# A change to a kernel

A Trainium2 kernel in raw Bass. Each change is traced through the code before it is run; then its result is given, and at the end why.

## The inputs

From the reference program:

~~~python
D_MODEL = 1024
BATCH = 1
SEQ = 128
DEPTH = 2
DEC_BATCH = 1
DEC_SEQ = 256
PAST_LEN = 128
GRID_W = 64
Q_BLOCK = 128
EPS = 1e-6
ROPE_THETA = 10000.0
N_EVEN = (DEPTH + 1) // 2
N_ODD = DEPTH // 2
N_MOD = 6
HY_DIM = D_MODEL // 2
HY_ORDER = 2
FILT_EMB = 33
FILT_BANDS = (FILT_EMB - 1) // 2
FILT_HIDDEN = 64
HY_MIN_DECAY = math.log(1e-2) / 1.5
HY_MAX_DECAY = math.log(1e-2) / 0.3
GQA_HEADS = 8
GQA_KV_HEADS = 2
GQA_HEAD_DIM = 64
GQA_Q = GQA_HEADS * GQA_HEAD_DIM
GQA_KV = GQA_KV_HEADS * GQA_HEAD_DIM
EVEN_IN = (HY_ORDER + 1) * HY_DIM + GQA_Q + 2 * GQA_KV
EVEN_OUT = HY_DIM + GQA_Q
MLA_HEADS = 16
MLA_NOPE_DIM = 64
MLA_ROPE_DIM = 32
MLA_QK_DIM = MLA_NOPE_DIM + MLA_ROPE_DIM
MLA_V_DIM = 64
MLA_Q_RANK = 256
MLA_KV_RANK = 128
ODD_IN = MLA_Q_RANK + MLA_KV_RANK + MLA_ROPE_DIM
ODD_OUT = MLA_HEADS * MLA_V_DIM
N_EXPERTS = 16
N_GROUPS = 4
EXPERTS_PER_GROUP = N_EXPERTS // N_GROUPS
TOP_K = 2
D_EXPERT = 256
~~~

The reference program's inputs, by name, type and shape:

~~~text
x_prompt: float32 [1, 128, 1024]
x_sample: float32 [1, 256, 1024]
cache_gqa_k: float32 [1, 1, 128, 2, 64]
cache_gqa_v: float32 [1, 1, 128, 2, 64]
cache_mla_ckv: float32 [1, 1, 128, 128]
cache_mla_krope: float32 [1, 1, 128, 32]
c: float32 [1, 1024]
c_ctx: float32 [1024]
norm_mix: float32 [2, 1024]
norm_ffn: float32 [2, 1024]
w_mod: float32 [2, 1024, 6144]
b_mod: float32 [2, 6144]
ev_w_in: float32 [1, 1024, 2304]
ev_conv_w: float32 [1, 3, 1536]
ev_conv_b: float32 [1, 1536]
ev_filt_w1: float32 [1, 33, 64]
ev_filt_b1: float32 [1, 64]
ev_filt_w2: float32 [1, 64, 64]
ev_filt_b2: float32 [1, 64]
ev_filt_w3: float32 [1, 64, 2048]
ev_filt_b3: float32 [1, 2048]
ev_filt_freq: float32 [1, 64]
ev_hy_bias: float32 [1, 2, 512]
ev_q_norm: float32 [1, 64]
ev_k_norm: float32 [1, 64]
ev_w_out: float32 [1, 1024, 1024]
od_w_in: float32 [1, 1024, 416]
od_q_lora_norm: float32 [1, 256]
od_kv_lora_norm: float32 [1, 128]
od_w_uq: float32 [1, 256, 1536]
od_w_ukv: float32 [1, 128, 2048]
od_q_norm: float32 [1, 96]
od_k_norm: float32 [1, 96]
od_w_out: float32 [1, 1024, 1024]
router_w: float32 [1024, 16]
router_bias: float32 [16]
moe_w_gate: float32 [2, 16, 1024, 256]
moe_w_up: float32 [2, 16, 1024, 256]
moe_w_down: float32 [2, 16, 256, 1024]
~~~

## The kernel

This version passes the check below. Parts that the changes do not touch are left out, as marked.

~~~python
import math
from contextlib import ExitStack
import numpy as np
import concourse.bass as bass
from concourse import mybir
F32 = mybir.dt.float32
F32R = mybir.dt.float32r
ALU = mybir.AluOpType
ACT = mybir.ActivationFunctionType
AXX = mybir.AxisListType.X
P = 128
D = 1024
KT = D // P
NPR, NSA, PAST = 128, 256, 128
T = NPR + NSA
NT = T // P
GRP = [0, 1, 1]
EPS = 1e-6
HY = D // 2
NCH = HY // P
HID, EMB = 64, 33
QH, KVH, HD = 8, 2, 64
MH, NOPE, ROPE, VD = 16, 64, 32, 64
QK = NOPE + ROPE
QR, KVR = 256, 128
ODD_IN = QR + KVR + ROPE
HG = 4
# ... lines 28 to 34 left out
TWO_PI_C = float(2 * math.pi - TWO_PI_A - TWO_PI_B)
# ... lines 36 to 41 stand in the diff
def shape_constants():
# ... lines 43 to 46 left out
    sel = np.zeros((P, 2, P))
# ... lines 48 to 60 left out
    cp, sp = odd_dft(NPR)
# ... lines 62 to 77 left out
        half, npair = width // 2, width // 4
# ... lines 79 to 93 left out
        self.turn = 0
        self.jobs = {}
    def stage(self, name, count, banks=None):
        out = []
        for i in range(count):
            if banks is None:
                b = self.turn
                self.turn = (self.turn + 1) % 8
            else:
                b = banks[i % len(banks)]
            out.append((b, self.uses[b]))
            self.uses[b] += 1
        self.jobs[name] = out
    def __getitem__(self, key):
        return self.jobs[key[0]][key[1]]
def build_step(nc, d, o):
    y_prompt, y_sample, st_k, st_v, st_ckv, st_kr = o
    units_gqa = [(t, h) for t in range(NT) for h in range(QH)]
    units_mla = [(t, h) for t in range(NT) for h in range(HG)]
    NHG = MH // HG
# ... lines 114 to 143 stand in the diff
    B.stage("x1tok", NT)
# ... lines 145 to 149 left out
    B.stage("kT", KVH)
# ... lines 151 to 158 stand in the diff
    B.stage("um", NT)
    B.stage("cT", NT + 1)
    for g in range(NHG):
# ... lines 162 to 164 left out
        B.stage(f"mkT{g}", NT + 1)
# ... lines 166 to 213 stand in the diff
        def sb(name, *shape):
            return ctx.enter_context(nc.sbuf_tensor(name, list(shape), F32))
        def sem(name):
            return ctx.enter_context(nc.semaphore(name))
        x = sb("x", P, NT, D)
        hT = sb("hT", P, KT, T)
        xn = sb("xn", P, NT, D)
        gb = sb("gb", P, 2, D)
        modrow = sb("modrow", P, 512)
        ident = sb("ident", P, P)
        rowsel = sb("rowsel", P, 2, P)
        chunksel = sb("chunksel", 24, 24, 2)
        bmod = sb("bmod", 24, 512)
        condraw = sb("condraw", P, 2, KT)
        condT = sb("condT", P, KT, 32)
        modT = sb("modT", P, 2, 6, KT, 2)
# ... lines 230 to 237 left out
        statA = sb("statA", P, 2, 40)
# ... lines 239 to 251 left out
        parts = ctx.enter_context(nc.sbuf_tensor("parts", [P, 17792], F32R))
# ... lines 253 to 257 left out
        before, slots, onesr = (scratch_e[:, P * i:P * (i + 1)] for i in range(3))
# ... lines 259 to 263 left out
        def view(off, *shape, parts=P):
            n = int(np.prod(shape))
            v = arena[0:parts, off:off + n]
            if len(shape) == 2:
                return v.rearrange("p (a b) -> p a b", b=shape[1])
            if len(shape) == 3:
                return v.rearrange("p (a b c) -> p a b c", b=shape[1], c=shape[2])
            if len(shape) == 4:
                return v.rearrange("p (a b c e) -> p a b c e", b=shape[1], c=shape[2], e=shape[3])
            return v
        H = view(0, 2, 2, NT, HY)
# ... lines 275 to 280 left out
        decay = view(9216, NT, HY)
        w3 = view(13312, 4, HY, parts=HID + 1)
# ... lines 283 to 293 left out
        hybias = gb[:, :, 0:HY]
# ... lines 295 to 304 left out
        um = view(0, NT, ODD_IN)
        cT = view(1248, 3, T)
# ... lines 307 to 315 stand in the diff
        q4T = view(7104, NT, HG, P, parts=QK)
        k4T = view(8640, HG, NT + 1, P, parts=QK)
        mprobs = view(10688, 2, T)
        mprobsT = view(11456, 2, 3, P)
# ... lines 320 to 336 stand in the diff
        moda_ready = sem("moda_ready")
        squares = sem("squares")
        meansq = sem("meansq")
        rootsq = sem("rootsq")
        xn_ready = sem("xn_ready")
        sin_arg, sin_done = sem("sin_arg"), sem("sin_done")
        filt_ready, esq_ready, eroot, escale_ready = sem("filt_ready"), sem("esq_ready"), sem("eroot"), sem("escale_ready")
# ... lines 344 to 381 left out
        def filled_wait(eng, stage, i=0):
            b, n = B[stage, i]
            eng.wait_ge(filled[b], n + 1)
            return ps[b]
        def drained_wait(eng, stage, i=0):
            b, n = B[stage, i]
            eng.wait_ge(drained[b], n + 1)
        def drain_inc(ins, stage, i=0):
            ins.then_inc(drained[B[stage, i][0]], 1)
        consts_loaded = {}
# ... lines 392 to 398 stand in the diff
        @block.sync
        def _(sp):
            def send(i, src, shape, wait):
                if wait is not None:
                    sp.wait_ge(piece_used, wait)
                sp.dma_start(ring_view(i, shape), src).then_inc(piece_full[i % RING], 16)
# ... lines 405 to 430 left out
            for entry in pieces:
                if entry is None:
                    send_experts(l)
                    l += 1
# ... lines 435 to 440 stand in the diff
                    send(i, *entry, i - RING + 1 if i >= RING else None)
                i += 1
        @block.gpsimd
        def _(pool):
            pool.memset(condT[:, :, :], 0.0).then_inc(cond_zero, 1)
# ... lines 446 to 487 left out
        def _(pe):
            def claim(stage, i=0):
                b, n = B[stage, i]
                if n:
                    pe.wait_ge(drained[b], n)
                return ps[b]
            def fill_inc(ins, stage, i=0):
                ins.then_inc(filled[B[stage, i][0]], 1)
            def weights(name, shape):
                i = at[name]
                pe.wait_ge(piece_full[i % RING], 16 * (i // RING + 1))
                return ring_view(i, shape)
            due = [0, piece_used]
            def piece_end(count=1):
                due[0] += count
            def product(out, lhsT, rhs, **kw):
                mm = pe.matmul(out, lhsT, rhs, **kw)
                if due[0]:
                    mm.then_inc(due[1], due[0])
                    due[:] = [0, piece_used]
                return mm
            def turn(out, src):
                mm = pe.transpose(out, src, ident[:, :])
                if due[0]:
# ... lines 512 to 549 stand in the diff
                    pe.wait_ge(xn_ready, (2 * l + which) * NT + t + 1)
                    for q in range(2):
                        bank = claim(stage, 2 * t + q)
                        for j in range(4):
                            mm = turn(bank[:, j * P:(j + 1) * P], xn[:, t, 4 * q + j::KT])
                        fill_inc(mm, stage, 2 * t + q)
# ... lines 556 to 571 left out
            def attention(tag, units, heads_n, lhs_q, rhs_k, v_of):
# ... lines 573 to 578 left out
                for i in range(n + 3):
# ... lines 580 to 593 left out
                    if i >= 3:
# ... lines 595 to 604 left out
                        if h == heads_n - 1:
# ... lines 606 to 611 stand in the diff
                    pe.wait_ge(drained[b], n)
                for i in range(6):
                    drained_wait(pe, f"htok{l}", i)
# ... lines 615 to 708 left out
                pe.wait_ge(aux_read[l], nb + 1)
# ... lines 710 to 716 stand in the diff
                bank = claim(f"router{l}")
# ... lines 718 to 722 left out
                for t in range(NT):
                    for q in range(2):
                        bank = claim(f"htok{l}", 2 * t + q)
# ... lines 726 to 732 stand in the diff
                product(bank[:, 0:12], before, sml[:, 5, 0:12], start=True, stop=False)
# ... lines 734 to 741 stand in the diff
            mm = pe.transpose(bank[:, 0:48], convraw, ident[0:48, 0:48])
            fill_inc(mm, "convT")
            loaded(pe, in_filt)
# ... lines 745 to 754 stand in the diff
                for t in range(NT):
                    for r in range(2):
# ... lines 757 to 762 stand in the diff
                        pe.wait_ge(esq_ready, od * NT + t + 1)
# ... lines 764 to 769 stand in the diff
                    bank = claim(f"spec{od}", r)
                    mm = product(bank[:, :], dftp[:, r, :], filt[:, 0, r, :], start=True, stop=True)
                    fill_inc(mm, f"spec{od}", r)
                for ft in range(2):
                    for r in range(2):
                        bank = claim(f"spec{od}", 2 + 2 * ft + r)
                        for k in range(2):
# ... lines 777 to 784 stand in the diff
# ... lines 785 to 870 left out
            def gqa_v(t, h):
                c0 = (QH + KVH) * HD + (h // 4) * HD
# ... lines 873 to 877 left out
            for t in range(NT):
                drained_wait(pe, "gO", t)
                bank = claim("goT", t)
# ... lines 881 to 887 stand in the diff
                drained_wait(pe, "goT", t)
# ... lines 889 to 891 left out
            for i in range(6):
                drained_wait(pe, "hT1.0", i)
# ... lines 894 to 907 left out
            for t in range(NT + 1):
                bank = claim("cT", t)
                srcs = [ckv_c] if t == NT else [um[:, t, c * P:(c + 1) * P] for c in range(3)]
                for c, src in enumerate(srcs):
                    mm = turn(bank[:, c * P:(c + 1) * P], src)
# ... lines 913 to 934 stand in the diff
                    for h in range(HG):
# ... lines 936 to 949 left out
            for g in range(NHG):
                for t in range(NT):
                    drained_wait(pe, f"mO{g}", t)
            for t in range(NT):
                for q in range(2):
                    bank = claim("moT", 2 * t + q)
# ... lines 956 to 962 stand in the diff
            moe(1)
        @block.scalar
        def _(act):
# ... lines 966 to 969 left out
            load(act, in_filt, filtc[:, 0:1], d["ev_filt_b1"].rearrange("a n -> n a"))
# ... lines 971 to 981 stand in the diff
            load(act, in_mod, bmod[:, :], d["b_mod"].rearrange("l (c n) -> (l c) n", n=512))
            for l in range(2):
# ... lines 984 to 989 stand in the diff
            load(act, in_x, x[:, 1:NT, :], d["x_sample"][0].rearrange("(t p) n -> p t n", p=P))
            loaded(act, in_cond)
            act.wait_ge(cond_zero, 1)
            for c in range(2):
                act.activation(condT[:, :, c], condraw[:, c, :], ACT.Silu).then_inc(cond_ready, 1)
            def copy_out(stage, i, dst, src, **kw):
                filled_wait(act, stage, i)
# ... lines 997 to 1012 stand in the diff
                for t in range(NT):
                    ins = act.activation(xn[:, t, :], x[:, t, :], ACT.Square, accum_out=ssq[:, s, t:t + 1])
                ins.then_inc(squares, 1)
# ... lines 1016 to 1022 stand in the diff
                    bank = filled_wait(act, f"hT{l}.{which}", i)
                    for j in range(4):
                        k = 4 * q + j
                        ins = act.activation(hT[:, k, t * P:(t + 1) * P], bank[:, j * P:(j + 1) * P], ACT.Identity,
                                             bias=modT[:, l, sh, k, GRP[t]:GRP[t] + 1],
                                             scale=modA[:, l, which, k, GRP[t]:GRP[t] + 1])
                    drain_inc(ins, f"hT{l}.{which}", i)
            def attention(tag, units):
# ... lines 1031 to 1033 left out
                for i, (t, h) in enumerate(units):
                    nk = P if t == 0 else T
                    act.wait_ge(negmax_ready, first + i + 1)
                    if i >= 2:
                        filled_wait(act, PT, i - 2)
                    bank = bank_of(S, i)
# ... lines 1040 to 1045 stand in the diff
                    act.wait_ge(gather_full[l], count)
                    act.activation(hTs[:, 0, 4 * half:4 * half + 4, :].rearrange("p a b -> p (a b)"), ps[6 + half][:, :],
                                   ACT.Copy).then_inc(hts_hi[l], 1)
# ... lines 1049 to 1068 left out
                with act.Fori(0, nb) as b:
                    for e in range(1, EPG + 1):
# ... lines 1071 to 1073 left out
                        if e == EPG:
                            act.wait_ge(y_full[l], b + 1)
                            for half in range(2):
                                ins = act.activation(ysb[:, 0, half * 512:half * 512 + 512], ps[half][:, :], ACT.Copy)
# ... lines 1078 to 1087 left out
                        else:
                            high(b, "C", e)
# ... lines 1090 to 1115 stand in the diff
                    copy_out("qkv", i, qkv[:, t, q * 256:(q + 1) * 256], bank_of("qkv", i)[:, 0:256])
            act.wait_ge(qvar, 1)
            act.activation(statA[:, 1, 0:30], statA[:, 0, 0:30], ACT.Sqrt).then_inc(qroot, 1)
            act.wait_ge(conv_copied, 1)
            for m in range(3 * NCH):
                bank = filled_wait(act, "uT", m)
# ... lines 1122 to 1130 left out
            for g in range(KVH):
                copy_out("kT", g, kT[:, g, :, :].rearrange("p a b -> p (a b)"), bank_of("kT", g)[0:HD, :])
# ... lines 1133 to 1139 stand in the diff
            for t in range(NT):
                copy_out("um", t, um[:, t, :], bank_of("um", t)[:, 0:ODD_IN])
# ... lines 1142 to 1148 stand in the diff
            for t in range(NT + 1):
# ... lines 1150 to 1153 left out
            for g in range(NHG):
# ... lines 1155 to 1162 left out
                act.activation(statA[:, 1, 0:28], statA[:, 0, 0:28], ACT.Sqrt).then_inc(qroot, 1)
# ... lines 1164 to 1167 left out
                attention(str(g), units_mla)
# ... lines 1169 to 1175 stand in the diff
            def settle():
# ... lines 1177 to 1193 stand in the diff
            def norm(s):
                dve.wait_ge(squares, s + 1)
                dve.tensor_scalar(ssq[:, s, :], ssq[:, s, :], 1.0 / D, EPS, ALU.mult, ALU.add).then_inc(meansq, 1)
                dve.wait_ge(rootsq, s + 1)
                dve.reciprocal(ssq[:, s, :], ssq[:, s, :])
                settle()
                for t in range(NT):
                    dve.tensor_scalar(xn[:, t, :], x[:, t, :], ssq[:, s, t:t + 1], None, ALU.mult).then_inc(xn_ready, 1)
            def modulate(l, which):
                settle()
                sh = 0 if which == 0 else 3
                for i in range(1, 6, 2):
                    t, q = i // 2, i % 2
                    bank = filled_wait(dve, f"hT{l}.{which}", i)
                    for j in range(4):
                        k = 4 * q + j
                        ins = dve.tensor_scalar(hT[:, k, t * P:(t + 1) * P], bank[:, j * P:(j + 1) * P],
                                                modA[:, l, which, k, GRP[t]:GRP[t] + 1],
                                                modT[:, l, sh, k, GRP[t]:GRP[t] + 1], ALU.mult, ALU.add)
                    drain_inc(ins, f"hT{l}.{which}", i)
            def attention(tag, units, heads, o_dst):
# ... lines 1215 to 1218 left out
                for i in range(n + 3):
                    if 2 <= i <= n + 1:
# ... lines 1221 to 1224 left out
                        if j >= 2:
                            tj, hj = units[j - 2]
                            if hj == heads - 1:
                                filled_wait(dve, O, tj)
                            else:
                                dve.wait_ge(pv_done, pvs + tj * (heads - 1) + hj + 1)
                        drain_inc(dve.tensor_copy(pT[:, j % 2, :, :].rearrange("p a b -> p (a b)")[:, 0:nk], bank[:, 0:nk]), PT, j)
                    if i < n:
                        t, h = units[i]
# ... lines 1234 to 1239 stand in the diff
                        settle()
                        bank = filled_wait(dve, O, t)
                        ins = dve.tensor_tensor(o_dst(t), bank[:, 0:heads * HD].rearrange("p (h e) -> p h e", e=HD),
                                                rinv[:, 0:heads].unsqueeze(2).broadcast_to([P, heads, HD]), ALU.mult)
                        drain_inc(ins, O, t)
# ... lines 1245 to 1367 left out
            def experts(l):
# ... lines 1369 to 1412 left out
                with dve.Fori(0, nb) as b:
# ... lines 1414 to 1444 left out
                    back_table()
# ... lines 1446 to 1458 stand in the diff
            for e in range(NE):
                dve.memset(rank_e[:, e:e + 1], float(NE - e))
            bank = filled_wait(dve, "convT")
            ins = dve.tensor_copy(convT[:, :, :], bank[:, 0:48].rearrange("p (a b) -> p a b", b=3 * NCH))
            drain_inc(ins, "convT")
# ... lines 1464 to 1466 left out
            for i in range(2):
# ... lines 1468 to 1473 left out
                for part in (TWO_PI_A, TWO_PI_B, TWO_PI_C):
                    settle()
# ... lines 1476 to 1481 stand in the diff
                        bank = filled_wait(dve, f"filt3.{od}", 2 * t + r)
                        drain_inc(dve.tensor_tensor(filt[:, t, r, :], bank[:, :], decay[:, t, :], ALU.mult), f"filt3.{od}", 2 * t + r)
# ... lines 1484 to 1491 left out
                    dve.tensor_tensor(sqs[:, t, :], filt[:, t, 1, :], filt[:, t, 1, :], ALU.mult)
# ... lines 1493 to 1498 stand in the diff
                    dve.drain().then_inc(eroot, 1)
                for g in range(2):
# ... lines 1501 to 1506 stand in the diff
                    ins = dve.tensor_tensor(H[:, od, r, ft, :], bank[:, :], esc[:, GRP[ft], :], ALU.mult)
                    drain_inc(ins, f"spec{od}", i)
                settle()
# ... lines 1510 to 1519 stand in the diff
            for t in range(NT):
                for q in range(3):
                    drained_wait(dve, "qkv", q * NT + t)
# ... lines 1523 to 1644 left out
~~~

## The check

Each version is built for the chip and then run in the instruction-level simulator with its race detector on. The run must end, and the outputs must be finite and agree with the reference within bounds. A version can fail by a data race, a semaphore race, a deadlock, NaN or inf, wrong values, a read of memory that it has not written, or a refusal by the build. The simulator fills memory that was never written with NaN and refuses most reads of bytes that still belong to an earlier tile.

## Change 1, to the kernel above

~~~diff
--- before.py
+++ after.py
@@ -36,6 +36,18 @@
 ROUNDER = 1.5 * 2.0**23
 SIN_MAX = 3.1415925
 SH1, SC1, G1, SH2, SC2, G2 = range(6)
+def halves(*vectors):
+    return [(l, v, half) for l, v in vectors for half in range(2)]
+CHUNKS = {
+    "start": halves((0, SH1), (0, SC1)),
+    "gqa": halves((0, G1), (0, SH2), (0, SC2), (1, SH1), (1, SC1)),
+    "ffn0": halves((0, G2)),
+    "mla": halves((1, G1), (1, SH2), (1, SC2)),
+    "ffn1": halves((1, G2)),
+}
+MODA_ORDER = [(0, 0), (0, 1), (1, 0), (1, 1)]
+GQA_AT = [3 + 2 * i for i in range(len(CHUNKS["gqa"]) + 1)]
+MLA_AT = [(i // 2, 3 + 5 * (i % 2)) for i in range(len(CHUNKS["mla"]) + 1)]
 def order(kind, e):
     return 3 * e + {"A": 0, "B": 1, "C": 5}[kind]
 FIRST_PIECES = (("A", 0), ("B", 0), ("A", 1), ("B", 1), ("C", 0))
@@ -114,30 +126,40 @@
     B = Banks()
     BANK_S, BANK_PT, BANK_O, BANK_M = [0, 1], [2, 3], [4, 5], [6, 7]
     SCATTER_BANKS = (6, 7, 0, 1, 4, 6)
-    def mod_stage(l, vectors):
-        for v in vectors:
-            for half in range(2):
-                B.stage(f"mod{l}.{v}.{half}", 1)
-                B.stage(f"modsel{l}.{v}.{half}", 2 if v in (G1, G2) else 1)
+    def mod_stage(where, i, banks=None):
+        chunks = CHUNKS[where]
+        if i < len(chunks):
+            l, v, half = chunks[i]
+            B.stage(f"mod{l}.{v}.{half}", 1, banks and [banks[i % 2]])
+        if 1 <= i <= len(chunks):
+            l, v, half = chunks[i - 1]
+            turn = banks and [banks[(i - 1) % 2], banks[i % 2]]
+            B.stage(f"modsel{l}.{v}.{half}", 2 if v in (G1, G2) else 1, turn)
     def moe_stage(l):
-        mod_stage(l, (SH2, SC2))
         B.stage(f"hT{l}.1", 6)
         B.stage(f"router{l}", 1)
         B.stage(f"htok{l}", 6)
-        mod_stage(l, (G2,))
+        for i in range(len(CHUNKS[f"ffn{l}"]) + 1):
+            mod_stage(f"ffn{l}", i)
         B.stage(f"rank{l}", 1)
-        if l == 0:
-            mod_stage(1, (SH1, SC1))
         B.jobs[f"moe{l}"] = list(B.uses)
     B.stage("convT", 1)
     B.stage("filt1", 1)
+    mod_stage("start", 0)
     B.stage("filt2", 1)
+    mod_stage("start", 1)
     for od in range(2):
         B.stage(f"filt3.{od}", 2 * NT)
+        if od == 0:
+            mod_stage("start", 2)
+        else:
+            B.stage("hT0.0", 6)
         B.stage(f"energy{od}", 2)
+        if od == 0:
+            mod_stage("start", 3)
         B.stage(f"spec{od}", 2 * NT)
-    mod_stage(0, (SH1, SC1))
-    B.stage("hT0.0", 6)
+        if od == 0:
+            mod_stage("start", 4)
     B.stage("qkv", 3 * NT)
     B.stage("uT", 3 * NCH)
     B.stage("vtok", NT)
@@ -151,8 +173,9 @@
     B.stage("gS", len(units_gqa), BANK_S)
     B.stage("gPT", len(units_gqa), BANK_PT)
     B.stage("gO", NT, BANK_O)
+    for i in range(len(GQA_AT)):
+        mod_stage("gqa", i, BANK_M)
     B.stage("goT", NT)
-    mod_stage(0, (G1,))
     B.stage("out0", 2 * NT)
     moe_stage(0)
     B.stage("hT1.0", 6)
@@ -166,48 +189,41 @@
         B.stage(f"mS{g}", len(units_mla), BANK_S)
         B.stage(f"mPT{g}", len(units_mla), BANK_PT)
         B.stage(f"mO{g}", NT, BANK_O)
+    for i in range(len(MLA_AT)):
+        mod_stage("mla", i, BANK_M)
     B.stage("moT", 2 * NT)
-    mod_stage(1, (G1,))
     B.stage("out1", 2 * NT)
     moe_stage(1)
     pieces, at = [], {}
     def piece(name, src, *shape):
         at[name] = len([q for q in pieces if q is not None])
         pieces.append((src, shape))
-    def mod_pieces(l, vectors):
-        for v in vectors:
-            for half in range(2):
-                c0 = v * D + half * 512
-                for kh in range(2):
-                    w = d["w_mod"][l].rearrange("(p j) n -> p j n", j=KT)
-                    piece(f"mod{l}.{v}.{half}.{kh}", w[:, 4 * kh:4 * kh + 4, c0:c0 + 512], 4, 512)
+    def mod_pieces(where):
+        for l, v, half in CHUNKS[where]:
+            c0 = v * D + half * 512
+            for kh in range(2):
+                w = d["w_mod"][l].rearrange("(p j) n -> p j n", j=KT)
+                piece(f"mod{l}.{v}.{half}.{kh}", w[:, 4 * kh:4 * kh + 4, c0:c0 + 512], 4, 512)
     def out_pieces(l, w):
         w = w.rearrange("(j p) n -> p j n", p=P)
         for half in range(2):
             for kh in range(2):
                 piece(f"out{l}.{half}.{kh}", w[:, 4 * kh:4 * kh + 4, half * 512:half * 512 + 512], 4, 512)
     def moe_pieces(l):
-        mod_pieces(l, (SH2, SC2))
-        mod_pieces(l, (G2,))
-        if l == 0:
-            mod_pieces(1, (SH1, SC1))
+        mod_pieces(f"ffn{l}")
         pieces.append(None)
         at[f"moe{l}"] = len([q for q in pieces if q is not None])
-    mod_pieces(0, (SH1, SC1))
+    mod_pieces("start")
     ev_in = d["ev_w_in"][0].rearrange("(p j) n -> p j n", j=KT)
     for q in (6, 7, 8, 0, 1, 2, 3, 4, 5):
         piece(f"in0.{q}", ev_in[:, :, 256 * q:256 * q + 256], KT, 256)
-    mod_pieces(0, (G1,))
+    mod_pieces("gqa")
     out_pieces(0, d["ev_w_out"][0])
     moe_pieces(0)
     od_in = d["od_w_in"][0].rearrange("(p j) n -> p j n", j=KT)
     for kh in range(2):
         piece(f"in1.{kh}", od_in[:, 4 * kh:4 * kh + 4, :], 4, ODD_IN)
-    w_uq = d["od_w_uq"][0].rearrange("(j p) n -> p j n", p=P)
-    for j in range(2):
-        piece(f"uq{j}", w_uq[:, j:j + 1, :], 1, MH * QK)
-    piece("ukv", d["od_w_ukv"][0].rearrange("(j p) n -> p j n", j=1), 1, MH * (NOPE + VD))
-    mod_pieces(1, (G1,))
+    mod_pieces("mla")
     out_pieces(1, d["od_w_out"][0])
     moe_pieces(1)
     with ExitStack() as ctx:
@@ -307,9 +323,11 @@
         cvT = view(2400, P)
         ckv_c = view(14100, KVR)
         kr_c = view(14228, ROPE)
-        lgain = view(14260, QR + KVR)
-        mgain = view(14644, 2, QK)
-        ropem = view(14836, 2, 2, ROPE)
+        lgain = view(2528, QR + KVR)
+        mgain = view(2912, 2, QK)
+        ropem = view(14260, 2, 2, ROPE)
+        w_q = view(14388, 2, MH * QK)
+        w_kv = view(17460, MH * (NOPE + VD))
         q4 = view(3392, NT, HG, QK)
         k4 = view(4544, NT + 1, HG, QK)
         v4 = view(6080, NT + 1, HG, VD)
@@ -320,17 +338,21 @@
         msq = view(12224, NT + 1, HG, QK)
         mrb = view(13760, 2, HG, ROPE)
         mtok = xn
-        junk = view(12300, 2 * NT, QR)
+        junk = view(12300, NT, QR + KVR)
         htok = xn
         gtmp = hT[:, :, :].rearrange("p a b -> p (a b)").rearrange("p (a b) -> p a b", b=512)
+        other_row = {"start": hT[:, :, :].rearrange("p a b -> p (a b)")[:, 0:512], "gqa": view(6144, 512),
+                     "ffn0": view(6144, 512), "mla": view(19508, 512), "ffn1": view(6144, 512)}
+        def modrow_of(where, i):
+            return modrow[:, :] if i % 2 == 0 else other_row[where]
         ps = [ctx.enter_context(nc.psum_tensor(f"ps{b}", [P, 512], F32)) for b in range(8)]
         filled = [sem(f"filled{b}") for b in range(8)]
         drained = [sem(f"drained{b}") for b in range(8)]
         piece_full = [sem(f"piece_full{s}") for s in range(RING)]
         piece_used = sem("piece_used")
         ring_free = sem("ring_free")
-        in_cond, in_x, in_mod, in_filt, in_dft, in_conv, in_attn, in_mla = (
-            sem(n) for n in ("in_cond", "in_x", "in_mod", "in_filt", "in_dft", "in_conv", "in_attn", "in_mla"))
+        in_cond, in_x, in_mod, in_filt, in_filt3, in_dft, in_conv, in_attn, in_mla, in_mla_w = (
+            sem(n) for n in ("in_cond", "in_x", "in_mod", "in_filt", "in_filt3", "in_dft", "in_conv", "in_attn", "in_mla", "in_mla_w"))
         cond_zero, cond_ready = sem("cond_zero"), sem("cond_ready")
         ones_set = sem("ones_set")
         modrow_used = sem("modrow_used")
@@ -392,7 +414,7 @@
         def load(eng, s, dst, src):
             eng.dma_start(dst, src).then_inc(s, 16)
             consts_loaded[s.name] = consts_loaded.get(s.name, 0) + 16
-        LOADS = {"in_cond": 2, "in_x": 2, "in_mod": 9, "in_filt": 11, "in_dft": 2, "in_conv": 2, "in_attn": 6, "in_mla": 7}
+        LOADS = {"in_cond": 2, "in_x": 2, "in_mod": 9, "in_filt": 6, "in_filt3": 5, "in_mla_w": 3, "in_dft": 2, "in_conv": 2, "in_attn": 6, "in_mla": 7}
         def loaded(eng, s):
             eng.wait_ge(s, 16 * LOADS[s.name])
         block = ctx.enter_context(nc.Block())
@@ -435,6 +457,10 @@
                     continue
                 if l == 1 and i == at["moe0"]:
                     sp.wait_ge(ring_free, 1)
+                if l == 1 and i == at["moe0"] + 2:
+                    for j in range(2):
+                        load(sp, in_mla_w, w_q[:, j, :], d["od_w_uq"][0, j * P:(j + 1) * P, :])
+                    load(sp, in_mla_w, w_kv, d["od_w_ukv"][0])
                 if l == 1 and i - at["moe0"] < RING:
                     send(i, *entry, None)
                 else:
@@ -512,38 +538,38 @@
                     mm.then_inc(due[1], due[0])
                     due[:] = [0, piece_used]
                 return mm
-            def mod_vectors(l, vectors):
-                for v in vectors:
-                    for half in range(2):
-                        name = f"mod{l}.{v}.{half}"
-                        bank = claim(name)
-                        if l == 0 and v == SH1 and half == 0:
-                            loaded(pe, in_mod)
-                            pe.wait_ge(cond_ready, 2)
-                        for kh in range(2):
-                            w = weights(f"{name}.{kh}", (4, 512))
-                            for g in range(4):
-                                mm = product(bank[32 * g:32 * g + 32, :], condT[:, 4 * kh + g, :], w[:, g, :],
-                                             start=kh == 0, stop=kh == 1)
-                            if kh == 0:
-                                mm.then_inc(piece_used, 1)
-                                product(bank[0:2, :], chunksel[:, l * 12 + 2 * v + half, :], bmod[:, :], start=False, stop=False)
-                        fill_inc(mm, name)
-                        piece_end()
-                        drained_wait(pe, name)
-                        sel = f"modsel{l}.{v}.{half}"
-                        if v in (G1, G2):
-                            for c in range(2):
-                                bank = claim(sel, c)
-                                for n0 in (0, 256):
-                                    mm = product(bank[:, n0:n0 + 256], rowsel[:, c, :], modrow[:, n0:n0 + 256], start=True, stop=True)
-                                fill_inc(mm, sel, c)
-                        else:
-                            bank = claim(sel)
-                            for j in range(KT):
-                                mm = product(bank[64 * half:64 * half + 64, 2 * j:2 * j + 2],
-                                               modrow[:, j::KT], rowsel[:, :, 0], start=True, stop=True)
-                            fill_inc(mm, sel)
+            def mod_step(where, i):
+                chunks = CHUNKS[where]
+                if i < len(chunks):
+                    l, v, half = chunks[i]
+                    name = f"mod{l}.{v}.{half}"
+                    bank = claim(name)
+                    if where == "start" and i == 0:
+                        loaded(pe, in_mod)
+                        pe.wait_ge(cond_ready, 2)
+                    for kh in range(2):
+                        w = weights(f"{name}.{kh}", (4, 512))
+                        for g in range(4):
+                            mm = product(bank[32 * g:32 * g + 32, :], condT[:, 4 * kh + g, :], w[:, g, :],
+                                         start=kh == 0, stop=kh == 1 and g > 0)
+                        mm.then_inc(piece_used, 1)
+                    fill_inc(product(bank[0:2, :], chunksel[:, l * 12 + 2 * v + half, :], bmod[:, :], start=False, stop=True), name)
+                if 1 <= i <= len(chunks):
+                    l, v, half = chunks[i - 1]
+                    row = modrow_of(where, i - 1)
+                    drained_wait(pe, f"mod{l}.{v}.{half}")
+                    sel = f"modsel{l}.{v}.{half}"
+                    if v in (G1, G2):
+                        for c in range(2):
+                            bank = claim(sel, c)
+                            for n0 in (0, 256):
+                                mm = product(bank[:, n0:n0 + 256], rowsel[:, c, :], row[:, n0:n0 + 256], start=True, stop=True)
+                            fill_inc(mm, sel, c)
+                    else:
+                        bank = claim(sel)
+                        for j in range(KT):
+                            mm = product(bank[64 * half:64 * half + 64, 2 * j:2 * j + 2], row[:, j::KT], rowsel[:, :, 0], start=True, stop=True)
+                        fill_inc(mm, sel)
             def norm_transposes(l, which):
                 stage = f"hT{l}.{which}"
                 for t in range(NT):
@@ -606,6 +632,10 @@
                             fill_inc(mm, O, t)
                         else:
                             mm.then_inc(pv_done, 1)
+                    if tag == "g" and i in GQA_AT:
+                        mod_step("gqa", GQA_AT.index(i))
+                    if tag != "g" and (int(tag), i) in MLA_AT:
+                        mod_step("mla", MLA_AT.index((int(tag), i)))
             def experts(l):
                 nb = blocks_of(pe, l)
                 for b, n in enumerate(B.jobs[f"moe{l}"]):
@@ -710,7 +740,6 @@
                 pe.wait_ge(split_ready[l], nb * 12 + 5)
                 turn(ps[3][:, 0:P], ident[:, :]).then_inc(ring_free, 1)
             def moe(l):
-                mod_vectors(l, (SH2, SC2))
                 norm_transposes(l, 1)
                 for i in range(6):
                     drained_wait(pe, f"hT{l}.1", i)
@@ -726,7 +755,8 @@
                         for j in range(4):
                             mm = turn(bank[:, j * P:(j + 1) * P], hT[:, 4 * q + j, t * P:(t + 1) * P])
                         fill_inc(mm, f"htok{l}", 2 * t + q)
-                mod_vectors(l, (G2,))
+                for i in range(3):
+                    mod_step(f"ffn{l}", i)
                 bank = claim(f"rank{l}")
                 pe.wait_ge(in_route, 32 * (l + 1))
                 pe.wait_ge(plan_sums[l], 1)
@@ -734,8 +764,6 @@
                 product(bank[:, 0:12], onesr, plan[:, 0:12], start=False, stop=True)
                 mm = product(bank[:, 12:16], onesr, plan[:, 12:16], start=True, stop=True)
                 fill_inc(mm, f"rank{l}")
-                if l == 0:
-                    mod_vectors(1, (SH1, SC1))
                 experts(l)
             loaded(pe, in_conv)
             bank = claim("convT")
@@ -745,10 +773,13 @@
             bank = claim("filt1")
             mm = product(bank[0:HID, 0:T], filtc[0:EMB, 3 + HID:3 + 2 * HID], zT, start=True, stop=True)
             fill_inc(mm, "filt1")
+            mod_step("start", 0)
             pe.wait_ge(sin_done, 1)
             bank = claim("filt2")
             mm = product(bank[0:HID, 0:T], filtc[:, 3:3 + HID], hidden[0:HID, :], start=True, stop=True)
             fill_inc(mm, "filt2")
+            mod_step("start", 1)
+            loaded(pe, in_filt3)
             pe.wait_ge(sin_done, 2)
             pe.wait_ge(ones_set, 1)
             for od in range(2):
@@ -757,6 +788,10 @@
                         bank = claim(f"filt3.{od}", 2 * t + r)
                         mm = product(bank[:, :], hidden[:, t * P:(t + 1) * P], w3[:, 2 * od + r, :], start=True, stop=True)
                         fill_inc(mm, f"filt3.{od}", 2 * t + r)
+                if od == 0:
+                    mod_step("start", 2)
+                else:
+                    norm_transposes(0, 0)
                 for g, tiles in enumerate(([0], [1, 2])):
                     bank = claim(f"energy{od}", g)
                     for t in tiles:
@@ -764,6 +799,7 @@
                         mm = product(bank[:, :], onesm, sqs[:, t, :], start=t == tiles[0], stop=t == tiles[-1])
                     fill_inc(mm, f"energy{od}", g)
                 if od == 0:
+                    mod_step("start", 3)
                     loaded(pe, in_dft)
                 pe.wait_ge(filt_ready, (od + 1) * NT)
                 for r in range(2):
@@ -777,8 +813,8 @@
                             mm = product(bank[:, :], dfts[:, r, k, ft * P:(ft + 1) * P], filt[:, 1 + k, r, :],
                                            start=k == 0, stop=k == 1)
                         fill_inc(mm, f"spec{od}", 2 + 2 * ft + r)
-            mod_vectors(0, (SH1, SC1))
-            norm_transposes(0, 0)
+                if od == 0:
+                    mod_step("start", 4)
             for i in range(6):
                 drained_wait(pe, "hT0.0", i)
             pe.wait_ge(spec_done, 12)
@@ -881,7 +917,6 @@
                 for c in range(4):
                     mm = turn(bank[:, c * P:(c + 1) * P], otok[:, t, c * P:(c + 1) * P])
                 fill_inc(mm, "goT", t)
-            mod_vectors(0, (G1,))
             for c in range(NCH):
                 drained_wait(pe, "inv1", c)
             for t in range(NT):
@@ -913,22 +948,19 @@
                 fill_inc(mm, "cT", t)
             for t in range(NT + 1):
                 drained_wait(pe, "cT", t)
-            wq = [weights(f"uq{j}", (1, MH * QK)) for j in range(2)]
-            wkv = weights("ukv", (1, MH * (NOPE + VD)))
+            loaded(pe, in_mla_w)
             for g in range(NHG):
                 for t in range(NT):
                     bank = claim(f"mq{g}", t)
                     for k in range(2):
                         mm = product(bank[:, 0:HG * QK], cT[:, k, t * P:(t + 1) * P],
-                                       wq[k][:, 0, g * HG * QK:(g + 1) * HG * QK], start=k == 0, stop=k == 1)
+                                       w_q[:, k, g * HG * QK:(g + 1) * HG * QK], start=k == 0, stop=k == 1)
                     fill_inc(mm, f"mq{g}", t)
                 for t in range(NT + 1):
                     bank = claim(f"mkv{g}", t)
                     lhs = cvT if t == NT else cT[:, 2, t * P:(t + 1) * P]
-                    mm = product(bank[:, :], lhs, wkv[:, 0, g * 512:(g + 1) * 512], start=True, stop=True)
+                    mm = product(bank[:, :], lhs, w_kv[:, g * 512:(g + 1) * 512], start=True, stop=True)
                     fill_inc(mm, f"mkv{g}", t)
-                if g == NHG - 1:
-                    piece_end(3)
                 pe.wait_ge(qk_ready, NT + 2 * (g + 1))
                 for t in range(NT):
                     bank = claim(f"mqT{g}", t)
@@ -956,7 +988,6 @@
                     for c in range(4):
                         mm = turn(bank[:, c * P:(c + 1) * P], mtok[:, t, (4 * q + c) * P:(4 * q + c + 1) * P])
                     fill_inc(mm, "moT", 2 * t + q)
-            mod_vectors(1, (G1,))
             for i in range(2 * NT):
                 drained_wait(pe, "moT", i)
             out_projection(1)
@@ -971,11 +1002,6 @@
             load(act, in_filt, filtc[:, 1:2], d["ev_filt_b2"].rearrange("a n -> n a"))
             load(act, in_filt, filtc[:, 2:3], d["ev_filt_freq"].rearrange("a n -> n a"))
             load(act, in_filt, filtc[:, 3:3 + HID], d["ev_filt_w2"][0])
-            load(act, in_filt, w3[0:HID, :, :], d["ev_filt_w3"][0].rearrange("k (a b) -> k a b", b=HY))
-            load(act, in_filt, w3[HID:HID + 1, :, :], d["ev_filt_b3"].rearrange("k (a b) -> k a b", b=HY))
-            load(act, in_filt, decay, d["decay"].rearrange("p (a b) -> p a b", b=HY))
-            load(act, in_filt, hybias[:, 0, :], d["ev_hy_bias"][0, 0].partition_broadcast(P))
-            load(act, in_filt, hybias[:, 1, :], d["ev_hy_bias"][0, 1].partition_broadcast(P))
             load(act, in_mod, ident[:, :], d["ident"])
             load(act, in_mod, rowsel[:, :, :], d["rowsel"].rearrange("p (a b) -> p a b", b=P))
             load(act, in_mod, chunksel[:, :, :], d["chunksel"].rearrange("p (a b) -> p a b", b=2))
@@ -984,6 +1010,11 @@
                 load(act, in_mod, gain[:, l, 0, :], d["norm_mix"][l].rearrange("(p j) -> p j", j=KT))
                 load(act, in_mod, gain[:, l, 1, :], d["norm_ffn"][l].rearrange("(p j) -> p j", j=KT))
             load(act, in_mod, routw[:, :, :], d["router_w"].rearrange("(p j) n -> p j n", j=KT))
+            load(act, in_filt3, w3[0:HID, :, :], d["ev_filt_w3"][0].rearrange("k (a b) -> k a b", b=HY))
+            load(act, in_filt3, w3[HID:HID + 1, :, :], d["ev_filt_b3"].rearrange("k (a b) -> k a b", b=HY))
+            load(act, in_filt3, decay, d["decay"].rearrange("p (a b) -> p a b", b=HY))
+            load(act, in_filt3, hybias[:, 0, :], d["ev_hy_bias"][0, 0].partition_broadcast(P))
+            load(act, in_filt3, hybias[:, 1, :], d["ev_hy_bias"][0, 1].partition_broadcast(P))
             load(act, in_conv, convraw[0:36, :], d["ev_conv_w"][0].rearrange("k (c n) -> (k c) n", n=P))
             load(act, in_conv, convraw[36:48, :], d["ev_conv_b"][0].rearrange("(c n) -> c n", n=P))
             load(act, in_x, x[:, 0, :], d["x_prompt"][0])
@@ -997,16 +1028,16 @@
                 drain_inc(act.activation(dst, src, kw.pop("func", ACT.Copy), **kw), stage, i)
             def bank_of(stage, i=0):
                 return ps[B[stage, i][0]]
-            def mod_rows(l, vectors):
-                for v in vectors:
-                    for half in range(2):
-                        name = f"mod{l}.{v}.{half}"
-                        bank = filled_wait(act, name)
-                        drain_inc(act.activation(modrow[:, :], bank[:, :], ACT.Copy), name)
-                        if v in (G1, G2):
-                            for c in range(2):
-                                sel = f"modsel{l}.{v}.{half}"
-                                copy_out(sel, c, gb[:, c, half * 512:half * 512 + 512], bank_of(sel, c)[:, :])
+            def mod_step(where, i):
+                chunks = CHUNKS[where]
+                if i < len(chunks):
+                    l, v, half = chunks[i]
+                    copy_out(f"mod{l}.{v}.{half}", 0, modrow_of(where, i), bank_of(f"mod{l}.{v}.{half}")[:, :])
+                if 1 <= i <= len(chunks) and chunks[i - 1][1] in (G1, G2):
+                    l, v, half = chunks[i - 1]
+                    for c in range(2):
+                        sel = f"modsel{l}.{v}.{half}"
+                        copy_out(sel, c, gb[:, c, half * 512:half * 512 + 512], bank_of(sel, c)[:, :])
             def norm(l, which, x_sem, x_count):
                 s = 2 * l + which
                 act.wait_ge(x_sem, x_count)
@@ -1016,7 +1047,7 @@
                 act.wait_ge(meansq, s + 1)
                 act.activation(ssq[:, s, :], ssq[:, s, :], ACT.Sqrt).then_inc(rootsq, 1)
             def modulate(l, which):
-                act.wait_ge(moda_ready, 2 * l + which + 1)
+                act.wait_ge(moda_ready, MODA_ORDER.index((l, which)) + 1)
                 sh = 0 if which == 0 else 3
                 for i in range(0, 6, 2):
                     t, q = i // 2, i % 2
@@ -1040,6 +1071,10 @@
                     ins = act.activation(pr[:, i % 2, 0:nk], bank[:, 0:nk], ACT.Exp, bias=negmax[:, i:i + 1],
                                          accum_out=psumexp[:, i:i + 1])
                     drain_inc(ins, S, i)
+                    if tag == "g" and i in GQA_AT:
+                        mod_step("gqa", GQA_AT.index(i))
+                    if tag != "g" and (int(tag), i) in MLA_AT:
+                        mod_step("mla", MLA_AT.index((int(tag), i)))
             def experts(l):
                 nb = blocks_of(act, l)
                 def inputs(half, count):
@@ -1090,26 +1125,27 @@
                             silu(b, e)
             def moe(l):
                 norm(l, 1, x_mixed, 2 * NT * (l + 1))
-                mod_rows(l, (SH2, SC2))
                 modulate(l, 1)
                 copy_out(f"router{l}", 0, sml[:, 0, 0:NT * NE], bank_of(f"router{l}")[:, 0:NT * NE], func=ACT.Sigmoid)
                 for i in range(6):
                     t, q = i // 2, i % 2
                     copy_out(f"htok{l}", i, htok[:, t, q * 512:q * 512 + 512], bank_of(f"htok{l}", i)[:, :])
-                mod_rows(l, (G2,))
-                if l == 0:
-                    mod_rows(1, (SH1, SC1))
+                for i in range(3):
+                    mod_step(f"ffn{l}", i)
                 experts(l)
             for i in range(2):
                 act.wait_ge(sin_arg, i + 1)
                 act.activation(hidden[0:HID, :], hidden[0:HID, :], ACT.Sin).then_inc(sin_done, 1)
+                mod_step("start", i)
+            mod_step("start", 2)
             for od in range(2):
                 for g in range(2):
                     act.wait_ge(eroot, 2 * od + g + 1)
                     act.activation(esc[:, g, :], esc[:, g, :], ACT.Sqrt).then_inc(escale_ready, 1)
-            mod_rows(0, (SH1, SC1))
-            norm(0, 0, in_x, 16 * LOADS["in_x"])
-            modulate(0, 0)
+                if od == 0:
+                    mod_step("start", 3)
+                    norm(0, 0, in_x, 16 * LOADS["in_x"])
+                    modulate(0, 0)
             for q in range(3):
                 for t in range(NT):
                     i = q * NT + t
@@ -1133,7 +1169,6 @@
             attention("g", units_gqa)
             for t in range(NT):
                 copy_out("goT", t, hT[:, 4:8, t * P:(t + 1) * P], bank_of("goT", t)[:, :].rearrange("p (a b) -> p a b", b=P))
-            mod_rows(0, (G1,))
             moe(0)
             norm(1, 0, x_done, 1)
             modulate(1, 0)
@@ -1142,7 +1177,7 @@
             act.drain()
             for t in range(NT):
                 act.activation(junk[:, t, 0:QR], um[:, t, 0:QR], ACT.Square, accum_out=statA[:, 0, t:t + 1])
-                ins = act.activation(junk[:, NT + t, 0:KVR], um[:, t, QR:QR + KVR], ACT.Square, accum_out=statA[:, 0, NT + t:NT + t + 1])
+                ins = act.activation(junk[:, t, QR:QR + KVR], um[:, t, QR:QR + KVR], ACT.Square, accum_out=statA[:, 0, NT + t:NT + t + 1])
             ins.then_inc(lora_sq, 1)
             act.wait_ge(lora_var, 1)
             act.activation(statA[:, 1, 0:2 * NT], statA[:, 0, 0:2 * NT], ACT.Sqrt).then_inc(lora_root, 1)
@@ -1169,7 +1204,6 @@
             for i in range(2 * NT):
                 t, q = i // 2, i % 2
                 copy_out("moT", i, hT[:, 4 * q:4 * q + 4, t * P:(t + 1) * P], bank_of("moT", i)[:, :].rearrange("p (a b) -> p a b", b=P))
-            mod_rows(1, (G1,))
             moe(1)
         @block.vector
         def _(dve):
@@ -1177,17 +1211,20 @@
                 dve.drain()
             def bank_of(stage, i=0):
                 return ps[B[stage, i][0]]
-            def mod_columns(l, vectors):
-                for v in vectors:
-                    for half in range(2):
-                        sel = f"modsel{l}.{v}.{half}"
-                        bank = filled_wait(dve, sel)
-                        rows = slice(64 * half, 64 * half + 64)
-                        drain_inc(dve.tensor_copy(modT[rows, l, v, :, :], bank[rows, 0:2 * KT].rearrange("p (a b) -> p a b", b=2)), sel)
-                which = 0 if SH1 in vectors else 1
+            def mod_step(where, i):
+                if not 1 <= i <= len(CHUNKS[where]) or CHUNKS[where][i - 1][1] in (G1, G2):
+                    return
+                l, v, half = CHUNKS[where][i - 1]
+                sel = f"modsel{l}.{v}.{half}"
+                bank = filled_wait(dve, sel)
+                rows = slice(64 * half, 64 * half + 64)
+                drain_inc(dve.tensor_copy(modT[rows, l, v, :, :], bank[rows, 0:2 * KT].rearrange("p (a b) -> p a b", b=2)), sel)
+                if half == 0 or v in (SH1, SH2):
+                    return
+                which = 0 if v == SC1 else 1
                 settle()
                 A = modA[:, l, which, :, :]
-                dve.tensor_scalar(A, modT[:, l, 3 * which + 1, :, :], 1.0, None, ALU.add)
+                dve.tensor_scalar(A, modT[:, l, v, :, :], 1.0, None, ALU.add)
                 settle()
                 g = gain[:, l, which, :].unsqueeze(2).broadcast_to([P, KT, 2])
                 dve.tensor_tensor(A, A, g, ALU.mult).then_inc(moda_ready, 1)
@@ -1234,6 +1271,10 @@
                         nk = P if t == 0 else T
                         bank = filled_wait(dve, S, i)
                         dve.tensor_reduce(negmax[:, i:i + 1], bank[:, 0:nk], AXX, ALU.max, negate=True).then_inc(negmax_ready, 1)
+                    if tag == "g" and i - 1 in GQA_AT:
+                        mod_step("gqa", GQA_AT.index(i - 1))
+                    if tag != "g" and (int(tag), i - 1) in MLA_AT:
+                        mod_step("mla", MLA_AT.index((int(tag), i - 1)))
                     if i >= 3 and units[i - 3][1] == heads - 1:
                         t = units[i - 3][0]
                         dve.reciprocal(rinv[:, 0:heads], psumexp[:, t * heads:(t + 1) * heads])
@@ -1446,13 +1487,10 @@
                     low(b, "C", EPG)
             def moe(l):
                 norm(2 * l + 1)
-                mod_columns(l, (SH2, SC2))
                 modulate(l, 1)
                 route(l)
                 dve.wait_ge(in_route, 32 * (l + 1))
                 make_plan(l)
-                if l == 0:
-                    mod_columns(1, (SH1, SC1))
                 experts(l)
             dve.memset(hidden[HID:HID + 1, :], 1.0)
             dve.memset(onesm, 1.0).then_inc(ones_set, 1)
@@ -1476,6 +1514,8 @@
                     dve.scalar_tensor_tensor(out=hid, in0=turns, scalar=-part, in1=hid, op0=ALU.mult, op1=ALU.add)
                 settle()
                 dve.tensor_scalar(hid, hid, SIN_MAX, -SIN_MAX, ALU.min, ALU.max).then_inc(sin_arg, 1)
+                mod_step("start", i)
+            loaded(dve, in_filt3)
             for od in range(2):
                 for t in range(NT):
                     for r in range(2):
@@ -1493,6 +1533,10 @@
                     dve.tensor_tensor(sqd, sqd, sqd, ALU.mult)
                     settle()
                     dve.tensor_tensor(sqs[:, t, :], sqs[:, t, :], sqd, ALU.add).then_inc(esq_ready, 1)
+                if od == 0:
+                    mod_step("start", 2)
+                else:
+                    modulate(0, 0)
                 for g in range(2):
                     bank = filled_wait(dve, f"energy{od}", g)
                     drain_inc(dve.tensor_scalar(esc[:, g, :], bank[:, :], 0.5, EPS, ALU.mult, ALU.add), f"energy{od}", g)
@@ -1501,6 +1545,9 @@
                     dve.wait_ge(escale_ready, 2 * od + g + 1)
                     dve.reciprocal(esc[:, g, :], esc[:, g, :])
                 settle()
+                if od == 0:
+                    mod_step("start", 3)
+                    norm(0)
                 for i in range(2 * NT):
                     ft, r = i // 2, i % 2
                     bank = filled_wait(dve, f"spec{od}", i)
@@ -1510,10 +1557,9 @@
                 for ft in range(NT):
                     dve.tensor_tensor(H[:, od, 0, ft, :], H[:, od, 0, ft, :], hybias[:, od, :], ALU.add)
                 dve.drain().then_inc(spec_done, 6)
-            loaded(dve, in_mod)
-            mod_columns(0, (SH1, SC1))
-            norm(0)
-            modulate(0, 0)
+                if od == 0:
+                    loaded(dve, in_mod)
+                    mod_step("start", 4)
             loaded(dve, in_attn)
             dve.tensor_scalar(qkgain[:, 0, :], qkgain[:, 0, :], HD ** -0.5, None, ALU.mult)
             QKH = QH + KVH
~~~

### Trace

1. The hunks, in order.
- `CHUNKS`, `MODA_ORDER`, `GQA_AT`, `MLA_AT`: new tables for the modulation chunks and the attention iterations that carry them.
- `mod_stage`, `moe_stage` and the stage list: PSUM bank and use numbers; "gqa" and "mla" take `BANK_M = [6, 7]`.
- Pieces: `mod_pieces(where)`; `uq`/`ukv` leave the ring.
- Views: `lgain`, `mgain`, `ropem`, `w_q`, `w_kv`, `junk`, `other_row`; semaphores `in_filt3`, `in_mla_w`.
- Sync queue: three loads on `in_mla_w`.
- PE, ACT, DVE: `mod_step` replaces the block forms, interleaved with the filter and both attentions; `norm(0)`/`modulate(0, 0)` move inside the `od` loop.

2. Table sizes. "gqa" has 5 vectors, so 10 chunks and 11 steps at i = 3, 5, ..., 23; there are 3 x 8 = 24 units, so ACT reaches i = 23. "mla" has 6 chunks and 7 steps at (0,3), (0,8), (1,3), (1,8), (2,3), (2,8), (3,3); 12 units and `NHG` = 4 cover them. The tables fit.

3. Start section, staged order against PE order. Staged: convT, filt1, step 0, filt2, step 1, filt3.0, step 2, energy0, step 3, spec0, step 4, filt3.1, hT0.0, energy1, spec1. The PE issues exactly this sequence. ACT runs steps 0 to 3, then `norm(0, ...)` and `modulate(0, 0)`. Step 4 gives ACT nothing to run, because no chunk 4 exists and chunk 3 is SC1. DVE runs step 4 after spec0, which raises `moda_ready` to 1. ACT's `modulate` waits for that 1, then for hT0.0, which the PE issues after filt3.1; DVE drains filt3.1 independently of ACT. No cycle.

4. Does the alternate row survive in the start section? It is `hT[..., 0:512]`, written by ACT for chunks 1 and 3. ACT's first `hT` write in `modulate(0, 0)` waits for `moda_ready`, which follows DVE's read of the modsel bank the PE filled from that row. The transitive order closes it. `modrow` for chunk 2 is written after `filled` of mod chunk 2, which the PE issues after chunk 0's selection; the Trainium skill's TensorE page says matmuls complete in program order.

5. MODA counts. Increments come in order (0,0) at start, (0,1) and (1,0) in gqa, (1,1) in mla. `MODA_ORDER.index(...) + 1` gives 1 to 4 in that order.

6. The changed matmul group. Four matmuls with `start=kh == 0` write disjoint 32-partition quadrants. The bias product then adds on rows 0 to 1, with `stop=True` and the fill increment. The g = 0 group is left open at kh = 1 and closed by the bias. This is consistent with quadrant-wise bit clearing.

7. Gqa interleave. Step 0 (i = 3): mod0 in bank 6. Step 1 (i = 5): mod1 in bank 7, modsel0 in 6 then 7. The second selection claims bank 7 after ACT drains mod1 at its iteration 5. Could ACT be stuck there? It needs negmax of unit 5 and PT of unit 3. The insertion sits at the end of the PE iteration; the lines that issue S and PT are left out, but ACT's own `filled_wait(act, PT, i - 2)` fits that iteration having issued them. Step 2 (i = 7): mod2 in bank 6 after modsel0's first copy, modsel1 in 7 then 6. Last step, i = 23: only modsel of chunk 9. DVE follows one iteration later, when `i - 1 in GQA_AT`. All gqa mod stages come after gO in the list and before goT, and gS, gPT, gO use banks 0 to 5, so no other use of 6 or 7 falls between.

8. Mla interleave. Here several groups exist, each with projections before its attention. The staging is:
`for g in range(NHG):` ... `B.stage(f"mkT{g}", NT + 1)` ... `B.stage(f"mO{g}", NT, BANK_O)`
and after the loop, at the outer indentation:
`for i in range(len(MLA_AT)): mod_stage("mla", i, BANK_M)`.
So every mla mod use is numbered after the stages of groups 0 to 3. The PE, however, executes step 0 inside group 0's attention at i = 3, before group 1 starts.

9. Does this matter? It does only if a stage of group 1, 2 or 3 uses bank 6 or 7. `mkT{g}` has no `banks`, so it rotates through all eight and takes 4 consecutive banks per group. The three staging lines before it are left out; the body claims mq (3), mkv (4) and mqT (3). If these rotate too, each group advances the turn by 14, which is 6 mod 8. Let group 0's mkT window start at s: groups 1 and 3 start at s+6 and s+2 (mod 8), and those two 4-wide windows together cover all eight banks. If mkT alone rotates, the advance is 4 and groups 1 and 2 cover all eight. If the hidden stages used `BANK_M` instead, they would land on 6 and 7 directly. Banks 6 and 7 thus receive later-group uses under each of these readings, including the one the printed `mkT` form suggests.

10. Following it. `stage` records `(b, self.uses[b])`. Let bank 6 have u uses through group 0 and w > 0 more in groups 1 to 3. Then mod chunk 0 (G1 of layer 1, half 0) gets n = u + w. At group 0, i = 3, the PE runs `claim(name)`, which is `if n: pe.wait_ge(drained[b], n)`. `drained[6]` can reach at most u, because the other w drains follow fills by matmuls that stand later in the PE's own program. The PE waits for itself. If bank 6 had no such use, the claim on bank 7 at (0,8) would meet the same condition.

11. Can another engine free it? Drains come from ACT or DVE only after `filled[b] >= n + 1`, and `filled` is raised by PE instructions. ACT reaches its group 0 i = 3 step and waits for `filled[6]` at n + 1; DVE runs out of filled banks soon after. All three stop.

12. Remaining places. The views stack: cvT ends at 2528, `lgain` at 2912, `mgain` at 3104, before q4 at 3392; `w_q` ends at 17460 and `w_kv` at 19508, where the mla row begins. The arena's size and some other users of those bytes are left out. `junk` ends at 12300 + 1152 = 13452, before mrb at 13760. `loaded(pe, in_mla_w)` waits for 48, matching three loads. `in_filt` keeps 6 and `in_filt3` has 5, summing to the former 11. `other_row["gqa"]` begins at 6144, where H ends; its further neighbours are left out.

13. Weighing. Nothing printed fails in the start section, gqa or the first expert layer. The mla bank numbering stops the PE at the first modulation step of group 0, independently of timing. A possible race through unprinted view neighbours ranks below it. The forecast is a deadlock: the mla mod uses of banks 6 and 7 are numbered after all four groups, but the first of them are claimed inside group 0.

Verdict before the run: it deadlocks (chance of passing: 5 in 100).

### Result

The version deadlocked.

~~~text
DeadlockException: Deadlock detected!
simulate(): machine quiescent with 6 timeline(s) still parked — deadlock:
  Core 0: PE waits for ACT, ACT waits for PE.
  The program has branches, so an instruction said to be still to come may never run.
  Core 0: PE is stuck at I-2480 (EventSemaphore, just before kernel.py:530): drained6 (Sem114) is 30 and must be >= 35. ACT I-4399 (Activation, kernel.py:1028) would add 1, but ACT is stuck at it; 15 more instructions would add to it.
  Core 0: ACT is stuck at I-4399 (Activation, kernel.py:1028): filled6 (Sem106) is 30 and must be >= 36. PE I-2490 (Matmult, kernel.py:530) would add 1, but comes 9 instructions after I-2480, where PE is stuck; 15 more instructions would add to it.
  Core 0: PL is stuck at I-639 (EventSemaphore, just before kernel.py:415): drained1 (Sem109) is 34 and must be >= 63. ACT I-4405 (Activation, kernel.py:1071) would add 1, but comes 4 instructions after I-4399, where ACT is stuck; 30 more instructions would add to it.
  Core 0: SP is stuck at I-345 (DMACopy, kernel.py:426): piece_used (Sem125) is 47 and must be >= 48. PE I-2484 (Matmult, kernel.py:530) would add 1, but comes 4 instructions after I-2480, where PE is stuck; 19 more instructions would add to it.
  Core 0: DVE is stuck at I-5861 (EventSemaphore, just before kernel.py:1268): filled2 (Sem102) is 33 and must be >= 34. PE I-2493 (Matmult, kernel.py:536) would add 1, but comes 11 instructions after I-2480, where PE is stuck; 31 more instructions would add to it.
~~~

## Trying a fix

Step 10 found it: PE at `claim(name)` needs `drained6` at 35 but has 30, so w is 5; ACT needs `filled6` at 36 for that chunk. A repair can number each mla step inside its own group, as PE runs it.

~~~diff
--- before.py
+++ after.py
@@ -190,6 +190,7 @@
         B.stage(f"mPT{g}", len(units_mla), BANK_PT)
         B.stage(f"mO{g}", NT, BANK_O)
-    for i in range(len(MLA_AT)):
-        mod_stage("mla", i, BANK_M)
+        for i in range(len(MLA_AT)):
+            if MLA_AT[i][0] == g:
+                mod_stage("mla", i, BANK_M)
     B.stage("moT", 2 * NT)
     B.stage("out1", 2 * NT)
~~~

Steps 0 and 1 now precede the group 1 projections in the numbering, 2 and 3 those of group 2, 4 and 5 those of group 3, as PE claims them. Each selection is drained within its group, and final use totals do not change. What the deadlock hid remains: groups 1 to 3, `out1` and the second expert layer, whose piece start moved from 70 to 67. Left-out ring code there is the main risk; a pass is likelier. Chance of passing: 77 in 100.

The patched version passed the check.

The run confirms that numbering each mla step inside its group clears the deadlock in the simulator; the patched version was not run on a chip. This cures the fault: only the use numbers change, and banks 6 and 7 stay as chosen. It adds no wait, and gives up neither an overlap nor a part of the change. The left-out ring code that the forecast feared raised no failure. The printed code shows no other place to mend.

## Why change 1 failed

The rule that decides the case comes from the code: use numbers in a bank must follow the order in which the claiming engine issues those uses. Before the change, `mod_stage(1, (G1,))` stood after the `moT` stage, and the PE likewise called `mod_vectors(1, (G1,))` after its `moT` transposes, so both orders agreed.

A chip would hang too (not run): the Trainium skill's architecture page has the engines synchronise only through semaphores, and this one cannot reach its count.

The trace in hindsight. The forecast was right, for the reported cause. Steps 8 to 11 decided it.

Step 10's u and w are 30 and 5. Step 9's 14 stages per group give 42 in groups 1 to 3, or 5 to 6 per bank, which fits, although three staging lines are left out and their rotation was assumed. Step 7's order of S and PT in the PE loop also rested on left-out lines.

The patched version keeps the same views and gqa placement, so the open doubt about view neighbours in steps 12 and 13 is settled for the simulator.

To carry over. When work that claims PSUM banks is moved, into a loop or elsewhere, compare where its uses are numbered with where the engine claims them; a use numbered after uses of the same bank that the engine issues later waits for drains of fills that the same engine has yet to issue.
